# A change to a kernel

A Trainium2 kernel in raw Bass. Each change is traced through the code before it is run; then its result is given, and at the end why.

## The inputs

From the reference program:

~~~python
D_MODEL = 1024
BATCH = 1
SEQ = 256
DEPTH = 2
N_A_LAYERS = DEPTH // 2
N_B_LAYERS = DEPTH - N_A_LAYERS
CONV_WIDTH = 3
FFN_HIDDEN = -(-8 * D_MODEL // (3 * 256)) * 256
N_HEADS = 16
N_KV_GROUPS = 4
HEADS_PER_GROUP = N_HEADS // N_KV_GROUPS
HEAD_DIM = 64
L_CMP = 32
D_CMP = 16
L_SLC = 64
N_SEL = 16
WINDOW = 512
CMP_HIDDEN = 256
Q_BLOCK = 64
N_KV_SETS = 6
RMS_EPS = 1e-5
NEG_INF = -1e30
FORCE_BONUS = 1e4
DEPTH_2 = 1
ATTN_WIDTH = D_MODEL // 2
ATTN_HEAD_DIM = 64
N_ATTN_HEADS = ATTN_WIDTH // ATTN_HEAD_DIM
MLSTM_WIDTH = D_MODEL - ATTN_WIDTH
N_MLSTM_HEADS = 4
MLSTM_HEAD_DIM = MLSTM_WIDTH // N_MLSTM_HEADS
MLSTM_CHUNK = 64
CONV_WIDTH_2 = 4
DILATED_PATTERNS = ((128, 1), (512, 4), (2048, 16))
ATTN_BLOCK = 128
ATTN_SCALE = ATTN_HEAD_DIM ** -0.5
D_FF = ((8 * D_MODEL // 3 + 255) // 256) * 256
N_MOD = 6
RMS_EPS_2 = 1e-6
IN_COLS = sum(IN_SPLITS)
_drawn_inputs = setup_inputs
def setup_inputs(seed=0):
    out = dict(first_inputs(seed))
    for name, value in second_inputs(seed + 1).items():
        if name != "x":
            out[name + "_2"] = value
    return out
def setup_inputs(seed=0):
    import zlib
    import numpy as np
    out = dict(_drawn_inputs(seed))
    spreads = {}
    factors = {'kv_norm': 7.14,
     'cmp_pe_k': 8.0,
     'cmp_pe_v': 8.0,
     'b_norm': 8.0,
     'f_norm': 2.959,
     'g_mix_2': 4.337,
     'b_conv_2': 64.0,
     'b_igate_2': 200.0,
     'q_norm_g_2': 8.0,
     'k_norm_g_2': 8.0,
     'mlstm_norm_g_2': 19.65,
     'g_ffn_2': 4.078}
    for name, (base, spread) in spreads.items():
        noise = np.random.default_rng([zlib.crc32(name.encode()), seed]).standard_normal(out[name].shape)
        drawn = base * np.exp(spread * noise) if base else spread * noise
        out[name] = __import__('jax').numpy.asarray(drawn.astype(out[name].dtype))
    for name, factor in factors.items():
        out[name] = (out[name] * factor).astype(out[name].dtype)
    return out
~~~

## The kernel

This version passes the check below. Parts that the changes do not touch are left out, as marked.

~~~python
from contextlib import ExitStack
import concourse.bass as bass
from concourse import mybir
F32 = mybir.dt.float32
F32R = mybir.dt.float32r
ALU = mybir.AluOpType
ACT = mybir.ActivationFunctionType
AX_X = mybir.AxisListType.X
P = 128
T = 256
TT = T // P
D = 1024
KT = D // P
FFN = 2816
FT = FFN // P
# ... lines 16 to 40 left out
FFNS = (F0, F1, F2)
# ... lines 42 to 46 left out
def plan_chunks():
# ... lines 48 to 62 left out
    steps(F1, FT, True)
    steps(MX, 14, False)
    steps(MO, 4, False)
    steps(F2, FT, True)
    return chunks, chunk_of
CHUNKS, CHUNK_OF = plan_chunks()
def layer_kernel(nc, t, out, last_stage=7):
    ctx = ExitStack()
    def sb(name, shape, dt=F32, on=ctx):
        return on.enter_context(nc.sbuf_tensor(name, shape, dt))
    def sem(name):
        return ctx.enter_context(nc.semaphore(name))
    g_raw = sb("g_raw", [P, 2, KT, 512])
# ... lines 76 to 83 stand in the diff
    over_y.close()
    ybuf = sb("ybuf", [P, KT, T])
    gu = sb("gu", [P, 2, 2, T])
    hid_hi = sb("hid_hi", [P, 2, T], F32R)
    hid_lo = sb("hid_lo", [P, 2, T], F32R)
    rstd = sb("rstd", [P, T])
# ... lines 90 to 136 left out
    xin_hi = sb("xin_hi", [P, KT, T + 2], F32R, on=over)
    xin_lo = sb("xin_lo", [P, KT, T + 2], F32R, on=over)
# ... lines 139 to 147 left out
    qk_m = sb("qk_m", [P, KT, T], on=over)
    v_m = sb("v_m", [P, TT, 512], on=over)
    og_s = sb("og_s", [P, NM, T], on=over)
    a_col = sb("a_col", [P, TT, NM], on=over)
# ... lines 152 to 159 stand in the diff
    over_b.close()
    over_b = ExitStack()
    sb("pad_b", [P, 4096], on=over_b)
    k_dup = sb("k_dup", [P, 2, NG, T], on=over_b)
    v_tok = sb("v_tok", [P, 2, TT, T], on=over_b)
# ... lines 165 to 167 left out
    e_odd = sb("e_odd", [P, 2, 768], on=over_b)
    c_tmp = sb("c_tmp", [P, 2 * T], on=over_b)
    sb("pad_x", [P, 2 * NG * 288 - 2 * 768 - 2 * T], on=over_b)
# ... lines 171 to 181 left out
    over_b = ExitStack()
# ... lines 183 to 197 left out
    ps = ctx.enter_context(nc.psum_tensor("ps", [P, 8, 512], F32))
# ... lines 199 to 203 left out
    ada_loaded = [sem("ada_loaded0"), sem("ada_loaded1")]
# ... lines 205 to 207 left out
    g_hi_made, g_lo_made = sem("g_hi_made"), sem("g_lo_made")
    d_hi_made, d_lo_made = sem("d_hi_made"), sem("d_lo_made")
    side_hi, side_lo = sem("side_hi"), sem("side_lo")
    g_done, g_evac = sem("g_done"), sem("g_evac")
    d_done, tail_done = sem("d_done"), sem("tail_done")
    opa_hi_made, opa_made = sem("opa_hi_made"), sem("opa_made")
    opb_hi_made, opb_made = sem("opb_hi_made"), sem("opb_made")
    ahead_hi_made, ahead_lo_made = sem("ahead_hi_made"), sem("ahead_lo_made")
    xin_hi_made, xin_made = sem("xin_hi_made"), sem("xin_made")
    csil_made = sem("csil_made")
    ada_turned = sem("ada_turned")
    fold_made, cmp_tok_copied, cmp_turned = sem("fold_made"), sem("cmp_tok_copied"), sem("cmp_turned")
    ada_added, ada_summed, mod_made = sem("ada_added"), sem("ada_summed"), sem("mod_made")
    res_added = sem("res_added")
    sq_made, ss_done, rms_made = sem("sq_made"), sem("ss_done"), sem("rms_made")
# ... lines 223 to 228 stand in the diff
    kv_copied = sem("kv_copied")
    b_cmp_made, cmp_hid_done, cmp_hid_silu = sem("b_cmp_made"), sem("cmp_hid_done"), sem("cmp_hid_silu")
    kc_done, kc_made = sem("kc_done"), sem("kc_made")
    gate_done, gate_exp, gate_turned, gates_copied = (sem("gate_done"), sem("gate_exp"), sem("gate_turned"),
# ... lines 233 to 255 left out
    def pair(bank, n=T):
        return ps[:, bank, 0:2 * n].rearrange("p (a n) -> p a n", a=2)
    def evacs(g):
        return g + 1 - FT * sum(g >= f + FT for f in FFNS) - max(0, min(MO - MX_ACT, g + 1 - MX_ACT))
    def gbank(g):
        return 6 if g in (QG + 2, QG + 3, WO) else 4 + g % 4
# ... lines 262 to 282 left out
    gate_row = gu[0:48, 0, 0, :]
    vrep = gu[:, 1, :, :]
    mod_rows = (e_odd[:, 1, :], gu[:, :, :, :].rearrange("p a b t -> p (a b t)")[:, 0:768])
# ... lines 286 to 291 left out
    blk16 = small[:, 0:8]
    def c_max(q):
        return small[:, 16 + 16 * q:32 + 16 * q]
    def shift_cols(slot):
# ... lines 296 to 301 stand in the diff
    def norm_index(n):
        return n if n < 5 else n - 1
    def e_of(h):
        return (e_even if h // 2 % 2 else e_odd)[:, h % 2, :]
# ... lines 306 to 309 left out
    A_FILL = {"n0": 0, "n1": 1, "n2": 2, "attn": 3, "n5": 4, "mix": 5, "n6": 6}
    B_FILL = {"b": 4, "n3": 12}
    def piece_ready(eng, n, j):
        if n == 0:
            eng.wait_ge(x_loaded[j], 16)
        elif n in (1, 3, 6):
            eng.wait_ge(g_evac, evacs({1: AO, 3: WO, 6: MO}[n] + j))
# ... lines 317 to 321 left out
    def released(eng, c):
# ... lines 323 to 327 left out
        else:
            eng.wait_ge(g_hi_made, g + 2)
            eng.wait_ge(g_lo_made, g + 2)
# ... lines 331 to 334 left out
        for first, n, w in ((BG, 4, t["a_w_in"][0]), (AO, 4, t["a_w_out"][0]), (KV, 6, t["w_kv"]),
                            (QG, 4, t["b_w_qg"][0]), (WO, 4, t["b_w_o"][0]),
                            (MX, 14, t["w_in_2"][0]), (MO, 4, t["w_out_2"][0])):
# ... lines 338 to 351 left out
    def _(sp):
# ... lines 353 to 381 left out
        def load_ffn(f):
            c0, g0, d0, dc0 = CHUNK_OF[FFNS[f]], FFNS[f], FT * f, FT // 2 * f
            for c in range(3):
                load_g(c0 + c)
                if c == 0 and f > 0:
                    sp.wait_ge(g_done, (WO if f == 1 else MO) + 1)
                if dc0 + c >= 2:
                    sp.wait_ge(d_hi_made, 2 * (dc0 + c - 1))
                    sp.wait_ge(d_lo_made, 2 * (dc0 + c - 1))
                load_d(f, c, (dc0 + c) % 2)
            wa, wb = ffn_weights(f)
            with sp.Fori(0, 4) as i:
                for r in range(2):
                    sp.wait_ge(g_hi_made, i * 4 + (g0 + 4 + 2 * r))
                    sp.wait_ge(g_lo_made, i * 4 + (g0 + 4 + 2 * r))
                    load_pair((c0 + 3 + r) % 2, wa, wb, i * 512 + 256 * (3 + r), i * 512 + 256 * (3 + r))
                    sp.wait_ge(d_hi_made, i * 4 + (d0 + 4 + 2 * r))
                    sp.wait_ge(d_lo_made, i * 4 + (d0 + 4 + 2 * r))
# ... lines 400 to 443 left out
    def _(pool):
# ... lines 445 to 469 left out
        for a, lo, w in ((1, 0, 256), (0, 256, 128)):
# ... lines 471 to 493 left out
        for lo, w in ((0, 256), (256, 128)):
# ... lines 495 to 503 left out
        pool.tensor_tensor(fold, ident[:, 0:64], ident[:, 64:128], ALU.add).then_inc(fold_made, 1)
# ... lines 505 to 538 left out
    def _(act):
        def split_g(g):
# ... lines 541 to 544 left out
            if g >= 2:
                act.wait_ge(g_done, g - 1)
            paired = CHUNKS[c][0] == "pair"
            act.activation(part_view(g_hi, g, paired), raw_step(g), ACT.Copy).then_inc(g_hi_made, 1)
        def split_ahead(g, buf):
            c = CHUNK_OF[g]
            act.wait_ge(g_loaded[c % 2], 32 * (c // 2 + 1))
            act.activation(buf[:, :, :], raw_step(g)[:, 0:4, :], ACT.Copy).then_inc(ahead_hi_made, 1)
        def split_rest(g):
            paired = CHUNKS[CHUNK_OF[g]][0] == "pair"
            act.wait_ge(g_done, g - 1)
            act.activation(part_view(g_hi, g, paired)[:, 4:8], raw_step(g)[:, 4:8], ACT.Copy).then_inc(g_hi_made, 1)
        def gained_hi(n, j, buf, signal, gain, first=0):
            piece_ready(act, n, j)
            for k in (2 * j, 2 * j + 1):
                act.activation(buf[:, k, :], xres[:, k, :], ACT.Identity, scale=par_col(gain, first + k)).then_inc(signal, 1)
# ... lines 561 to 563 left out
        def root(n):
            act.wait_ge(ss_done, n + 1)
            e = 1 if n == 6 else 0
            act.activation(rstd[:, :], ps[:, 0, 0:T], ACT.Sqrt, scale=1.0 / D, bias=eps[:, e:e + 1]).then_inc(rms_made, 1)
        def product_and_gained(first, n, buf, signal, gain, gain_first):
            for s in range(4):
                if s < 3:
                    act.wait_ge(g_done, first + s + 1)
# ... lines 572 to 578 left out
        def hi_of_y(fills):
            for buf, signal, y0, bias in fills:
                for k in range(KT):
                    act.wait_ge(y_made, y0 + k + 1)
                    if bias is None:
                        act.activation(buf[:, k, :], ybuf[:, k, :], ACT.Copy).then_inc(signal, 1)
                    else:
                        act.activation(buf[:, k, :], ybuf[:, k, :], ACT.Identity, bias=mod_col(bias + k)).then_inc(signal, 1)
        def split_d(dslot, slot, loaded, free, j):
            act.wait_ge(d_loaded[slot], loaded)
            if free is not None:
                act.wait_ge(d_done, free)
            act.activation(d_hi[:, dslot, :], d_raw[:, slot, j, :], ACT.Copy).then_inc(d_hi_made, 1)
        def ffn(f):
            g0, d0, c0, dc0 = FFNS[f], FT * f, CHUNK_OF[FFNS[f]], FT // 2 * f
# ... lines 594 to 610 stand in the diff
                act.activation(hid_hi[:, r % 2, :], gu[:, r % 2, 1, :], ACT.Copy).then_inc(hid_hi_made, 1)
                c = dc0 + r // 2
                if not ahead or f == 2:
                    free = None if first and d0 + r < 2 else s4 + (d0 + r - 1)
                    split_d(r % 2, c % 2, i * 16 + 16 * (c // 2 + 1), free, r % 2)
                if tail:
                    split_g(g0 + 20 + r + 2)
            split_g(g0 + 2)
            if f < 2:
                for r in range(2):
                    c = dc0 + r // 2
                    split_d(r % 2, c % 2, 16 * (c // 2 + 1), None if d0 + r < 2 else d0 + r - 1, r % 2)
            root((1, 3, 6)[f])
            if f == 2:
                act.activation(small[:, 12:14], eps[:, 0:2], ACT.Silu)
            split_g(g0 + 3)
            for r in range(4):
                step(0, r, first=True, ahead=r < 2)
            with act.Fori(1, 5) as i:
                for r in range(4):
                    step(i, r)
            for r in range(2):
                step(5, r, tail=True)
# ... lines 634 to 639 left out
        for q in range(4):
# ... lines 641 to 643 left out
            for s in range(2):
                act.activation(part_view(g_hi, s, True)[:, ks], raw_step(s)[:, ks],
                               ACT.Copy).then_inc(first_hi if q < 3 else g_hi_made, 1)
        for j in range(4):
            squares(0, j)
        for h in range(2):
            ks = slice(4 * h, 4 * h + 4)
            act.wait_ge(second_loaded[h], 32)
            if h == 0:
                act.wait_ge(g_done, CV + 1)
            act.activation(part_view(g_hi, 2, True)[:, ks], raw_step(2)[:, ks],
                           ACT.Copy).then_inc(g_hi_made if h else first_hi, 1)
        split_g(CV + 3)
        root(0)
        for i in range(8):
            act.wait_ge(g_done, CV + i + 1)
            if i >= 2:
                act.wait_ge(g_evac, i - 1)
            act.activation(gu[:, i % 2, 0, :], ps[:, gbank(CV + i), 0:T], ACT.Copy).then_inc(c_copied, 1)
            if i in SPLIT_BEHIND_COPY:
                split_g(CV + SPLIT_BEHIND_COPY[i])
        act.activation(csil[:, :], par_col("c_2", 0, 8), ACT.Silu).then_inc(csil_made, 1)
        act.wait_ge(side_loaded, 64)
        act.activation(qg_hi[:, :, :], qg_raw[:, :, :], ACT.Copy).then_inc(side_hi, 1)
        act.activation(if_hi[:, :, 0:NM], if_raw[:, :, 0:NM], ACT.Copy)
        act.activation(if_hi[:, :, 32:36], if_raw[:, :, NM:2 * NM], ACT.Copy).then_inc(side_hi, 1)
        for s in range(4):
            split_g(BG + s + 2)
            act.wait_ge(g_evac, BG + s + 1)
            act.activation(opb_hi[:, 2 * s:2 * s + 2, :], ybuf[:, 2 * s:2 * s + 2, :], ACT.Copy).then_inc(opb_hi_made, 1)
# ... lines 674 to 676 left out
        if last_stage >= 3:
# ... lines 678 to 686 left out
            def pad_copies(s):
                act.wait_ge(g_evac, evacs(KV + s))
# ... lines 689 to 692 left out
                act.activation(x[HD:P, :, 0, 0:T - 1], tiles[0:HD, :, 1:T], ACT.Copy).then_inc(kv_copied, 1)
            def key_copies(s):
                act.wait_ge(g_evac, evacs(KV + s))
# ... lines 696 to 698 left out
                act.activation(k[HD:P, :, 0, :], tiles[0:HD], ACT.Copy).then_inc(kv_copied, 1)
# ... lines 700 to 705 left out
            def tokens_copy(w):
                act.wait_ge(cmp_hid_done, w + 1)
                act.activation(hid_tok(w), ps[:, w, 0:256], ACT.Copy).then_inc(cmp_tok_copied, 1)
# ... lines 709 to 711 left out
            act.activation(hid_cmp[:, 0, :, :, :].rearrange("p a g n -> p (a g n)"), ps[:, 0, 256:384],
                           ACT.Silu).then_inc(cmp_hid_silu, 1)
# ... lines 714 to 718 left out
            for a in range(2):
                src = ps[:, 1, 256 + a * 64:256 + (a + 1) * 64].rearrange("p (g n) -> p g n", g=NG)
                act.activation(vrep[:, a, :].rearrange("p (g h n) -> p g h n", g=NG, h=4),
                               src.unsqueeze(2).to_broadcast([P, NG, 4, 16]), ACT.Silu).then_inc(cmp_hid_silu, 1)
# ... lines 723 to 771 left out
        if last_stage >= 5:
# ... lines 773 to 791 left out
            def tap_conv(s):
                act.wait_ge(act_evac, s - 3)
                for a in range(2):
                    i = 2 * ((s - 5) // 2) + a
                    act.activation(qk_m[:, i, :], zpad[:, a, 1:T + 1], ACT.Identity, scale=par_col("w_conv_2", i),
                                   bias=par_col("b_conv_2", i)).then_inc(conv_tapped, 1)
# ... lines 798 to 805 left out
            def head_log(s):
                b = MX_COLS[s]
                act.wait_ge(qk_ss, s + 1)
                act.activation(ybuf[:, 2 * b:2 * b + 2, :], pair(s % 2), ACT.Ln, scale=1.0 / HD,
                               bias=eps[:, 1:2]).then_inc(qk_root, 1)
# ... lines 811 to 832 left out
            def decay_exps(heads):
                act.wait_ge(a_made, 1)
                for m in heads:
                    act.wait_ge(arg_made, m + 1)
                    act.activation(decay[:, m, 0:256], decay[:, m, 0:256], ACT.Exp, bias=a_col[:, 0, m:m + 1])
                    act.activation(decay[:, m, 256:384], decay[:, m, 256:384], ACT.Exp,
                                   bias=a_col[:, 1, m:m + 1]).then_inc(decay_made, 1)
# ... lines 840 to 903 left out
        if last_stage >= 6:
# ... lines 905 to 920 left out
            act.activation(l_den[:, :], ps[:, gbank(MO + 2), 0:T], ACT.Square).then_inc(den_sq, 1)
# ... lines 922 to 925 left out
            for m in range(NM):
                act.wait_ge(mix_made, m + 1)
                act.activation(opa_hi[:, 4 + m, :], mix[:, m, :], ACT.Copy).then_inc(opa_hi_made, 1)
            act.wait_ge(lss_done, 4)
            for g in (F2, F2 + 1):
                c = CHUNK_OF[g]
                act.wait_ge(g_loaded[c % 2], 32 * (c // 2 + 1))
                act.activation(part_view(g_hi, g, True)[:, 0:4], raw_step(g)[:, 0:4], ACT.Copy).then_inc(ahead_hi_made, 1)
            act.wait_ge(mod_made, 2)
            for s in range(5):
                if s < 4:
                    act.wait_ge(g_done, MO + s + 1)
# ... lines 938 to 941 left out
                if s >= 1:
                    piece_ready(act, 6, s - 1)
                    for k in (2 * s - 2, 2 * s - 1):
                        act.activation(xin_hi[:, k, 0:T], xres[:, k, :], ACT.Identity,
                                       scale=gmod[:, 8 + k:9 + k]).then_inc(xin_hi_made, 1)
# ... lines 947 to 957 left out
    def _(dve):
# ... lines 959 to 963 left out
        def split_g(g):
# ... lines 965 to 967 left out
            dve.wait_ge(g_hi_made, g + 1)
            dve.tensor_tensor(part_view(g_lo, g, paired), raw_step(g), part_view(g_hi, g, paired).bitcast(F32),
                              ALU.subtract).then_inc(g_lo_made, 1)
# ... lines 971 to 974 left out
        def split_rest(g):
            paired = CHUNKS[CHUNK_OF[g]][0] == "pair"
            dve.wait_ge(g_hi_made, g + 1)
            dve.tensor_tensor(part_view(g_lo, g, paired)[:, 4:8], raw_step(g)[:, 4:8],
                              part_view(g_hi, g, paired)[:, 4:8].bitcast(F32), ALU.subtract).then_inc(g_lo_made, 1)
# ... lines 980 to 1005 left out
        def gained_lo(j, hi, lo, hi_signal, hi0, lo_signal, gain, first=0):
            for k in (2 * j, 2 * j + 1):
                dve.wait_ge(hi_signal, hi0 + k + 1)
                dve.scalar_tensor_tensor(out=lo[:, k, :], in0=xres[:, k, :], scalar=par_col(gain, first + k),
                                         in1=hi[:, k, :].bitcast(F32), op0=ALU.mult,
                                         op1=ALU.subtract).then_inc(lo_signal, 1)
        def invert_rms(n):
            dve.wait_ge(rms_made, n + 1)
            own(dve.reciprocal(rstd[:, :], rstd[:, :]))
        def fill_a(fill, gain, bias=None):
            return (opa_hi, opa_lo, opa_hi_made, 8 * A_FILL[fill], opa_made, gain, bias)
        def split_d(dslot, slot, n, j):
# ... lines 1018 to 1028 stand in the diff
                else:
                    dve.wait_ge(ada_added, i * 8 + 48 * f + k)
                    ins = dve.scalar_tensor_tensor(out=acc, in0=raw, scalar=csil[:, k:k + 1], in1=acc,
                                                   op0=ALU.mult, op1=ALU.add)
                ins.then_inc(ada_added, 1)
        def make_mod(half):
            n, rows32 = 24 * half, mod_rows[half]
            dve.wait_ge(ada_summed, half + 1)
# ... lines 1037 to 1039 left out
            dve.wait_ge(ada_turned, half + 1)
            sums = rows32.rearrange("p (c m) -> p c m", m=32)[:, :, 0]
            own(dve.tensor_tensor(mod[:, n:n + 24], sums, par_col("b_ada_2", n, 24), ALU.add))
            dve.scalar_tensor_tensor(out=gmod[:, 8 * half:8 * half + 8], in0=mod[:, n + 8:n + 16], scalar=1.0,
                                     in1=par_col("g_ffn_2" if half else "g_mix_2", 0, 8),
                                     op0=ALU.add, op1=ALU.mult).then_inc(mod_made, 1)
        def ffn(f, norm, follow=None):
            g0, d0, c0, dc0 = FFNS[f], FT * f, CHUNK_OF[FFNS[f]], FT // 2 * f
            def step(i, r, tail=False, ahead=False):
                s4 = i * 4
                g, u = gu[:, r % 2, 0, :], gu[:, r % 2, 1, :]
# ... lines 1051 to 1059 stand in the diff
                    dve.tensor_tensor(u, g, u, ALU.mult).then_inc(hid_made, 1)
                else:
                    dve.scalar_tensor_tensor(out=u, in0=u, scalar=shift_cols(r % 2)[:, 1:2], in1=g,
                                             op0=ALU.add, op1=ALU.mult).then_inc(hid_made, 1)
                if not tail and not ahead:
                    c = c0 + (r + 2) // 2
# ... lines 1066 to 1071 stand in the diff
                c = dc0 + r // 2
                if not ahead or f == 2:
                    split_d(r % 2, c % 2, s4 + (d0 + r + 1), r % 2)
                elif r == 0:
                    split_d(1, c % 2, d0 + 2, 1)
                if tail and r == 0:
# ... lines 1078 to 1086 stand in the diff
            invert_rms(norm)
            for r in range(4):
                step(0, r, ahead=r < 2)
            if f == 1:
                dve.wait_ge(mod_made, 1)
                own(dve.tensor_tensor(gmod[:, 0:8], gmod[:, 0:8], par_col("final_norm", 0, 8), ALU.mult))
                own(dve.tensor_scalar(q_gain, par_col("q_norm_g_2"), HD ** -0.5, None, ALU.mult))
            with dve.Fori(1, 5) as i:
                for r in range(4):
                    step(i, r)
            for r in range(2):
                step(5, r, tail=True)
            for k in range(KT if f == 2 else 0):
                if k < 6:
                    dve.wait_ge(tail_done, 6 + k // 2 + 1)
                else:
                    dve.wait_ge(d_done, d0 + FT)
                dve.scalar_tensor_tensor(out=xres[:, k, :], in0=pair(k // 2)[:, k % 2, :], scalar=mod_col(40 + k),
                                         in1=xres[:, k, :], op0=ALU.mult, op1=ALU.add).then_inc(res_added, 1)
            for j in range(4 if f < 2 else 0):
                if j < 3:
                    dve.wait_ge(tail_done, 3 * f + j + 1)
                else:
                    dve.wait_ge(d_done, d0 + FT)
                x = xres[:, 2 * j:2 * j + 2, :]
                dve.tensor_tensor(x, pair(j), x, ALU.add).then_inc(res_added, 1)
# ... lines 1113 to 1116 left out
        def evac(ins, g):
            ins.then_inc(g_evac, 1)
            dve.wait_ge(g_evac, evacs(g))
        dve.wait_ge(par_loaded, 16)
        for q in range(4):
# ... lines 1122 to 1124 left out
            for s in range(2):
                if q < 3:
                    dve.wait_ge(first_hi, 2 * q + s + 1)
                else:
                    dve.wait_ge(g_hi_made, s + 1)
                dve.tensor_tensor(part_view(g_lo, s, True)[:, ks], raw_step(s)[:, ks],
                                  part_view(g_hi, s, True)[:, ks].bitcast(F32),
                                  ALU.subtract).then_inc(first_lo if q < 3 else g_lo_made, 1)
# ... lines 1133 to 1157 left out
        for s in range(4):
            y = ybuf[:, 2 * s:2 * s + 2, :]
            own(dve.tensor_tensor(y, y, rstd[:, :].unsqueeze(1).to_broadcast([P, 2, T]), ALU.mult))
            dve.wait_ge(g_done, BG + s + 1)
# ... lines 1162 to 1164 left out
            dve.wait_ge(opb_hi_made, s + 1)
            dve.tensor_tensor(opb_lo[:, 2 * s:2 * s + 2, :], y, opb_hi[:, 2 * s:2 * s + 2, :].bitcast(F32),
                              ALU.subtract).then_inc(opb_made, 1)
        split_g(AO + 1)
        def add_product(first, *operand):
            hi, lo, hi_signal, hi0, lo_signal, gain, gain_first = operand
            for s in range(4):
                if s == 3:
                    gained_lo(2, hi, lo, hi_signal, hi0, lo_signal, gain, gain_first)
                dve.wait_ge(g_done, first + s + 1)
# ... lines 1175 to 1191 left out
        if last_stage >= 3:
# ... lines 1193 to 1202 left out
            def cmp_blocks(w):
                pe = par_col("cmp_pe_v" if w else "cmp_pe_k", 0, 16)
                for q in range(2):
                    x = x_cmp[:, w, :, 16 * q:16 * q + 256].rearrange("p g (n l two) -> p l g n two", l=8, two=2)
                    e = pe[:, 8 * q:8 * q + 8].unsqueeze(2).unsqueeze(3).to_broadcast([P, 8, NG, 16])
                    dve.tensor_tensor(b_cmp[:, 8 * q:8 * q + 8, :, :], x[:, :, :, :, 0], e, ALU.add).then_inc(b_cmp_made, 1)
# ... lines 1209 to 1283 left out
            def shift(h):
                dve.wait_ge(scored, h + 1)
                dve.wait_ge(bias_made, h + 1)
                for a, b, lo, w in SOFTMAX:
                    i = 4 * (h % 2) + 2 * a + b
                    src = ps[:, 2 * (h % 2) + (1 - a), b * w:(b + 1) * w]
                    bias = bias_h[:, h % 2, 0:256] if a else bias_h[:, h % 2, 256:384]
# ... lines 1291 to 1496 left out
        if last_stage >= 6:
# ... lines 1498 to 1518 left out
            dve.scalar_tensor_tensor(out=l_root[:, :], in0=l_den[:, :], scalar=1e-6 * P, in1=ps[:, gbank(MO + 3), 0:T],
                                     op0=ALU.mult, op1=ALU.add).then_inc(lms_made, 1)
# ... lines 1521 to 1535 left out
            for s in range(5):
                if s < 3:
                    split_rest(MO + s + 2)
                if s < 4:
                    dve.wait_ge(g_done, MO + s + 1)
# ... lines 1541 to 1546 left out
                if s == 1:
                    dve.wait_ge(xin_hi_made, 1)
                    dve.tensor_tensor(xin_lo[:, :, T:T + 2], mod[:, 24:32].unsqueeze(2).to_broadcast([P, KT, 2]),
                                      xin_hi[:, :, T:T + 2].bitcast(F32), ALU.subtract)
                for k in ((), (0, 1), (), (2, 3), (4, 5, 6, 7))[s]:
                    dve.wait_ge(xin_hi_made, k + 1)
                    dve.scalar_tensor_tensor(out=xin_lo[:, k, 0:T], in0=xres[:, k, :], scalar=gmod[:, 8 + k:9 + k],
                                             in1=xin_hi[:, k, 0:T].bitcast(F32), op0=ALU.mult,
                                             op1=ALU.subtract).then_inc(xin_made, 1)
# ... lines 1556 to 1562 left out
    def _(pe):
        def g_step(g, hi, lo, ready, tokens_out=False, waited=False, ks=range(KT), first_half=None, ahead=None,
                   hi_ready=None, late_lo=False):
            slot = g % 2
            b = gbank(g)
            if not waited and ks[0] == 0:
                pe.wait_ge(g_hi_made, g + 1)
                if not late_lo:
                    pe.wait_ge(g_lo_made, g + 1)
                if g >= 4:
                    g_free(g - 4)
            passes = ((0, 2), (1,)) if hi_ready else ((0, 1), (2,)) if late_lo else ((0, 1, 2),)
            for i, products in enumerate(passes):
                if late_lo and i == 1:
                    pe.wait_ge(g_lo_made, g + 1)
                for k in ks:
                    if hi_ready and i == 0:
                        hi_ready(k)
                    elif hi_ready or i == 0:
                        ready(k)
                    if first_half is not None:
                        hi, lo = first_half if k < 4 else (opa_hi, opa_lo)
                    w_hi, w_lo = (w[:, k, :] for w in ahead) if ahead else (w[:, slot, k, :] for w in (g_hi, g_lo))
                    sides = ((w_hi, hi), (w_hi, lo), (w_lo, hi))
                    for a in range(2):
                        for n in products:
                            wt, xt = sides[n][0], sides[n][1][:, k, :]
                            st = dict(start=(k == 0 and n == 0 and (a == 0 or g >= F2)),
                                      stop=(k == KT - 1 and n == passes[-1][-1]), skip_group_check=True)
                            if g >= F2:
                                mm = pe.matmul(gate_and_up(g)[:, a, 0:T + 2], wt[:, a * P:(a + 1) * P], xt, **st)
                            elif tokens_out:
                                mm = pe.matmul(pair(b)[:, a, :], xt[:, a * P:(a + 1) * P], wt, **st)
                            else:
# ... lines 1597 to 1606 stand in the diff
                return
            pe.wait_ge(g_evac, evacs(g))
        def no_wait(k):
            pass
        def filled(signal, before, per=1):
            return lambda k: pe.wait_ge(signal, before + k // per + 1)
        def a_filled(fill):
            return filled(opa_made, 8 * A_FILL[fill])
        def a_hi_filled(fill):
            return filled(opa_hi_made, 8 * A_FILL[fill])
        def sum_squares(n):
            pe.wait_ge(sq_added, norm_index(n) + 1)
            parts = 1 if n < 4 else 2
# ... lines 1620 to 1622 left out
        def ada_rows(half):
            pe.wait_ge(ada_added, 48 * (half + 1))
# ... lines 1625 to 1633 left out
        def both_squares():
# ... lines 1635 to 1637 left out
                for k in (2 * j, 2 * j + 1):
                    mm = pe.matmul(ps[:, 0, 0:T], gain_sq[:, k, :], ybuf[:, k, :], start=(k == 0), stop=(k == KT - 1))
            mm.then_inc(ss_done, 1)
            pe.wait_ge(sq_added, 5)
# ... lines 1642 to 1654 stand in the diff
                pe.wait_ge(d_lo_made, i * 4 + (d0 + r + 1))
                pe.wait_ge(hid_lo_made, i * 4 + (d0 + r + 1))
                for a in range(KT):
                    for n, (w, x) in enumerate(((d_hi, hid_hi), (d_hi, hid_lo), (d_lo, hid_hi))):
                        mm = pe.matmul(pair(a // 2)[:, a % 2, :], w[:, r % 2, a * P:(a + 1) * P], x[:, r % 2, :],
                                       start=(s == 0 and a % 2 == 0 and n == 0), stop=(s == FT - 1 and n == 2),
                                       skip_group_check=True)
                    if s == FT - 1 and a in (1, 3, 5):
# ... lines 1663 to 1677 stand in the diff
            with pe.Fori(1, 5) as i:
                for r in range(4):
                    both(i, r, None)
            d_step(5, 0, 20)
            d_step(5, 1, 21)
        pe.wait_ge(consts, c_basic)
        unread(18)
        def by_quarter(s, q):
            def ready(k):
                if k == 2 * q:
                    if q < 3:
                        pe.wait_ge(first_hi, 2 * q + s + 1)
                        pe.wait_ge(first_lo, 2 * q + s + 1)
                    else:
                        pe.wait_ge(g_hi_made, s + 1)
                        pe.wait_ge(g_lo_made, s + 1)
                if s == 0:
                    pe.wait_ge(opa_made, k + 1)
            return ready
        for q in range(4):
            for s in range(2):
                g_step(CV + s, opa_hi, opa_lo, by_quarter(s, q), waited=True, ks=range(2 * q, 2 * q + 2))
        sum_squares(0)
        def third_step(k):
            if k == 0:
                pe.wait_ge(first_hi, 7)
            if k == 4:
                pe.wait_ge(g_hi_made, 3)
        g_step(CV + 2, opa_hi, opa_lo, third_step, waited=True, late_lo=True)
        for s in range(3, 8):
            g_step(CV + s, opa_hi, opa_lo, no_wait, late_lo=True)
        for s in range(4):
            g_step(BG + s, opa_hi, opa_lo, no_wait, late_lo=True)
        for s in range(4):
            if s == 0:
                g_step(AO, opb_hi, opb_lo, filled(opb_made, 0, 2), hi_ready=filled(opb_hi_made, 0, 2))
# ... lines 1714 to 1720 stand in the diff
                pe.wait_ge(b_cmp_made, 2 * w + 2)
                pe.wait_ge(g_loaded[c % 2], 32 * (c // 2 + 1))
                for l in range(16):
                    q = 64 * (l % 2)
                    mm = pe.matmul(ps[q:q + 64, w, 0:256], b_cmp[:, l, :, :].rearrange("p g n -> p (g n)"),
                                   w1_view(c % 2)[:, l, :], start=(l < 2), stop=(l >= 14), skip_group_check=True)
                mm.then_inc(cmp_hid_done, 1)
            def cmp_turn(w):
                pe.wait_ge(fold_made, 1)
                pe.wait_ge(cmp_tok_copied, w + 1)
                for a in range(2):
                    mm = pe.matmul(ps[:, w, 256 + 64 * a:320 + 64 * a], hid_tok(w)[:, a * P:(a + 1) * P], fold,
                                   start=True, stop=True, skip_group_check=True)
                mm.then_inc(cmp_turned, 1)
            for s in range(6):
                if s == 0:
                    g_step(KV, opa_hi, opa_lo, a_filled("n2"), hi_ready=a_hi_filled("n2"))
                else:
                    g_step(KV + s, opa_hi, opa_lo, no_wait, tokens_out=s in (3, 5), late_lo=True)
                if s == 1:
                    sum_squares(2)
                if s == 2:
                    pe.wait_ge(g_evac, evacs(KV))
# ... lines 1744 to 1773 left out
            pe.wait_ge(g_evac, evacs(KV + 4))
            for k in range(KT):
                pe.wait_ge(opb_made, B_FILL["b"] + k + 1)
# ... lines 1777 to 1780 left out
            g_step(QG, opb_hi, opb_lo, no_wait)
# ... lines 1782 to 1788 left out
            pe.wait_ge(g_evac, evacs(KV + 5))
# ... lines 1790 to 1800 left out
            def query_units(first, n):
                for u in range(first, first + n):
# ... lines 1803 to 1805 left out
                    if u == KT:
                        pe.wait_ge(g_evac, evacs(QG + 2))
                    g_step(s, opb_hi, opb_lo, no_wait, ks=range(k, k + 1))
# ... lines 1809 to 1827 left out
            def values(j):
# ... lines 1829 to 1840 left out
                for e in range(2):
                    pe.matmul(ps[HD * e:HD * e + HD, 7, 0:T], vc_blk[:, 2 * j + e, :], pct[:, j // 4, :],
                              start=False, stop=True, skip_group_check=True).then_inc(pv_done, 1)
            pe.wait_ge(g_evac, evacs(QG))
            pe.wait_ge(ada_turned, 1)
            scores(0)
            g_step(QG + 1, opb_hi, opb_lo, no_wait, ks=range(5))
            scores(1)
            g_step(QG + 1, opb_hi, opb_lo, no_wait, ks=range(5, KT))
            query_units(0, 3)
            pe.wait_ge(kc_made, 4)
            pe.wait_ge(g_evac, evacs(QG + 1))
# ... lines 1853 to 1874 left out
            pe.wait_ge(g_evac, evacs(QG + 2))
# ... lines 1876 to 1878 left out
            pe.wait_ge(g_evac, evacs(QG + 3))
# ... lines 1880 to 1905 left out
            out_units(0, 7, 1)
            out_units(1, 2, 6)
            for s in (2, 3):
                if s == 2:
# ... lines 1910 to 1916 stand in the diff
            for a, lo, w in ((1, 0, 256), (0, 256, 128)):
                for i, r in ((0, 4), (1, 16)):
                    mm = pe.matmul(ps[:, 1, lo:lo + w], comb[0:r, i, a * P:(a + 1) * P], comb[0:r, i, 0:w],
                                   start=(i == 0), stop=(i == 1))
            mm.then_inc(comb_done, 1)
            unread(5)
            def gate_inputs():
                pe.wait_ge(rms_made, 6)
                for k in range(KT):
                    for n, (w, x) in enumerate(((if_hi, opa_hi), (if_hi, opa_lo), (if_lo, opa_hi))):
# ... lines 1927 to 1984 left out
            for s in range(14):
                if s == 0:
                    g_step(MX, opa_hi, opa_lo, a_filled("n5"), hi_ready=a_hi_filled("n5"))
                else:
                    g_step(MX + s, opa_hi, opa_lo, no_wait, tokens_out=s in MX_V, late_lo=True)
# ... lines 1990 to 2029 left out
        if last_stage >= 6:
            def mix_step(s, ks, ahead=None):
                g_step(MO + s, None, None, a_filled("mix") if s == 0 else no_wait, ks=ks, first_half=(dil_hi, dil_lo),
                       waited=ahead is not None, ahead=ahead)
# ... lines 2034 to 2037 left out
            def lstm_sums(heads):
                for m in heads:
                    pe.wait_ge(ls_made, m + 1)
                    for s in range(2):
                        mm = pe.matmul(ps[:, m, s * P:T], v_m[:, s, m * P:(m + 1) * P],
                                       decay[:, m, 256 * s:256 + 128 * s], start=(s == 0), stop=(s == 1),
                                       skip_group_check=True)
                    mm.then_inc(num_done, 1)
                for s in range(2):
                    for m in heads:
                        mm = pe.matmul(ps[32 * m:32 * m + 32, gbank(MO + 2), s * P:T], ones[:, 0:32],
                                       decay[:, m, 256 * s:256 + 128 * s], start=(s == 0), stop=(s == 1),
                                       skip_group_check=True)
# ... lines 2051 to 2084 left out
            mix_step(3, range(4), (mo3_hi, mo3_lo))
            mix_step(0, range(4, 8))
            mix_step(1, range(4, 8))
            for s in (2, 3):
                pe.wait_ge(g_hi_made, MO + s + 1)
# ... lines 2090 to 2096 stand in the diff
    return a.reshape(-1, P)
def kernel(**inputs):
    import numpy as np
    import concourse.bacc as bacc
# ... lines 2101 to 2123 left out
~~~

## The check

Each version is built for the chip and then run in the instruction-level simulator with its race detector on. The run must end, and the outputs must be finite and agree with the reference within bounds. A version can fail by a data race, a semaphore race, a deadlock, NaN or inf, wrong values, a read of memory that it has not written, or a refusal by the build. The simulator fills memory that was never written with NaN and refuses most reads of bytes that still belong to an earlier tile.

## Change 1, to the kernel above

~~~diff
--- before.py
+++ after.py
@@ -76,8 +76,8 @@
     g_hi = sb("g_hi", [P, 2, KT, 256], F32R)
     g_lo = sb("g_lo", [P, 2, KT, 256], F32R)
     xres = sb("xres", [P, KT, T])
-    opa_hi = sb("opa_hi", [P, KT, T], F32R)
-    opa_lo = sb("opa_lo", [P, KT, T], F32R)
+    opa = sb("opa", [P, KT, 2 * T], F32R)
+    opa_hi, opa_lo = opa[:, :, 0:T], opa[:, :, T:2 * T]
     over_y = ExitStack()
     mo3_hi = sb("mo3_hi", [P, 4, T], F32R, on=over_y)
     mo3_lo = sb("mo3_lo", [P, 4, T], F32R, on=over_y)
@@ -152,8 +152,8 @@
     sb("pad_a", [P, 8192 - 7168 - 8], on=over)
     ctx.push(over)
     over_b = ExitStack()
-    opb_hi = sb("opb_hi", [P, KT, T], F32R, on=over_b)
-    opb_lo = sb("opb_lo", [P, KT, T], F32R, on=over_b)
+    opb = sb("opb", [P, KT, 2 * T], F32R, on=over_b)
+    opb_hi, opb_lo = opb[:, :, 0:T], opb[:, :, T:2 * T]
     d_raw = sb("d_raw", [P, 2, 2, D], on=over_b)
     d_hi = sb("d_hi", [P, 2, D], F32R, on=over_b)
     d_lo = sb("d_lo", [P, 2, D], F32R, on=over_b)
@@ -223,6 +223,7 @@
     y_made = sem("y_made")
     sq_added, ms_made = sem("sq_added"), sem("ms_made")
     c_copied = sem("c_copied")
+    cross_copied, gu_summed = sem("cross_copied"), sem("gu_summed")
     gu_made, gate_scaled, k_copied, r_turned = sem("gu_made"), sem("gate_scaled"), sem("k_copied"), sem("r_turned")
     silu_made, hid_made, hid_hi_made, hid_lo_made = (sem("silu_made"), sem("hid_made"),
                                                      sem("hid_hi_made"), sem("hid_lo_made"))
@@ -296,6 +297,7 @@
         return small[:, 48 + 2 * slot:50 + 2 * slot]
     def gate_and_up(g):
         return ps[:, 4 + 2 * (g % 2):6 + 2 * (g % 2), :]
+    HI_COLS, LO_COLS, BOTH_COLS = slice(0, T), slice(T, 2 * T), slice(0, 2 * T)
     def kv_tiles(s):
         return gu[:, s % 4 // 2 if s >= 2 else s, :, :]
     q_gain = small[:, 8:9]
@@ -594,17 +596,27 @@
             def step(i, r, tail=False, first=False, ahead=False):
                 s4 = i * 4
                 g = gu[:, r % 2, 0, :]
-                act.wait_ge(gu_made, s4 + (d0 + r + 1))
+                def silu():
+                    act.wait_ge(gu_made, s4 + (d0 + r + 1))
+                    if f < 2:
+                        act.activation(g, g, ACT.Silu).then_inc(silu_made, 1)
+                    else:
+                        act.activation(g, g, ACT.Silu, bias=shift_cols(r % 2)[:, 0:1]).then_inc(silu_made, 1)
                 if f < 2:
-                    act.activation(g, g, ACT.Silu).then_inc(silu_made, 1)
+                    act.wait_ge(g_done, s4 + (g0 + r + 1))
+                    if not first or d0 + r >= 2:
+                        act.wait_ge(hid_lo_made, s4 + (d0 + r - 1))
+                    act.activation(gu[:, r % 2, :, :], gate_and_up(r)[:, :, T:2 * T], ACT.Copy).then_inc(cross_copied, 1)
                 else:
-                    act.activation(g, g, ACT.Silu, bias=shift_cols(r % 2)[:, 0:1]).then_inc(silu_made, 1)
+                    silu()
                 if not tail and not ahead:
                     c = c0 + (r + 2) // 2
                     act.wait_ge(g_loaded[c % 2], i * 32 + 32 * (c // 2 + 1))
                     act.wait_ge(g_done, s4 + (g0 + r + 1))
                     act.activation(part_view(g_hi, g0 + r, True), raw_cols(c % 2, r % 2, True),
                                    ACT.Copy).then_inc(g_hi_made, 1)
+                if f < 2:
+                    silu()
                 act.wait_ge(hid_made, s4 + (d0 + r + 1))
                 if not first or d0 + r >= 2:
                     act.wait_ge(d_done, s4 + (d0 + r - 1))
@@ -1018,11 +1030,12 @@
             dve.wait_ge(d_hi_made, n)
             dve.tensor_tensor(d_lo[:, dslot, :], d_raw[:, slot, j, :], d_hi[:, dslot, :].bitcast(F32),
                               ALU.subtract).then_inc(d_lo_made, 1)
-        def ada_pair(f, i, q):
+        def ada_pair(f, i, q, parts=(0, 1)):
             m0 = 24 * f + q
-            dve.wait_ge(ada_loaded[q % 2], i * 32 + 16 * (m0 // 2 + 1))
             acc = ada_acc[:, bass.ds(i * 512 + 3072 * f, 512)]
-            for half in range(2):
+            for half in parts:
+                if half == 0:
+                    dve.wait_ge(ada_loaded[q % 2], i * 32 + 16 * (m0 // 2 + 1))
                 k, raw = 2 * q + half, ada_raw[:, q % 2, half, :]
                 if k == 0:
                     ins = dve.tensor_scalar(acc, raw, csil[:, 0:1], None, ALU.mult)
@@ -1051,9 +1064,17 @@
                 dve.wait_ge(g_done, s4 + (g0 + r + 1))
                 if f == 2:
                     dve.tensor_copy(shift_cols(r % 2).unsqueeze(2), gate_and_up(r)[:, :, T:T + 1])
-                product = gate_and_up(r)[:, :, 0:T] if f == 2 else pair(gbank(g0 + r))
+                product = gate_and_up(r)[:, :, 0:T]
+                if f < 2:
+                    dve.wait_ge(cross_copied, s4 + (d0 + r + 1))
+                    dve.tensor_tensor(gu[:, r % 2, :, :], product, gu[:, r % 2, :, :], ALU.add).then_inc(gu_summed, 1)
+                    dve.wait_ge(gu_summed, s4 + (d0 + r + 1))
+                    product = gu[:, r % 2, :, :]
                 dve.tensor_tensor(gu[:, r % 2, :, :], product,
                                   rstd[:, :].unsqueeze(1).to_broadcast([P, 2, T]), ALU.mult).then_inc(gu_made, 1)
+                with_ada = f < 2 and not tail and not ahead
+                if with_ada:
+                    ada_pair(f, i, r, (0,))
                 dve.wait_ge(gu_made, s4 + (d0 + r + 1))
                 dve.wait_ge(silu_made, s4 + (d0 + r + 1))
                 if f < 2:
@@ -1066,6 +1087,8 @@
                     dve.wait_ge(g_hi_made, s4 + (g0 + r + 3))
                     dve.tensor_tensor(part_view(g_lo, g0 + r, True), raw_cols(c % 2, r % 2, True),
                                       part_view(g_hi, g0 + r, True).bitcast(F32), ALU.subtract).then_inc(g_lo_made, 1)
+                if with_ada:
+                    ada_pair(f, i, r, (1,))
                 dve.wait_ge(hid_hi_made, s4 + (d0 + r + 1))
                 dve.tensor_tensor(hid_lo[:, r % 2, :], u, hid_hi[:, r % 2, :].bitcast(F32),
                                   ALU.subtract).then_inc(hid_lo_made, 1)
@@ -1078,9 +1101,6 @@
                     split_g(g0 + 22)
                 elif ahead and r == 0:
                     split_g(g0 + 3)
-                if f < 2:
-                    if not tail and not ahead:
-                        ada_pair(f, i, r)
             split_g(g0 + 2)
             if f < 2:
                 split_d(0, dc0 % 2, d0 + 1, 0)
@@ -1597,10 +1617,35 @@
                                 mm = pe.matmul(pair(b)[:, a, :], wt[:, a * P:(a + 1) * P], xt, **st)
             if ks[-1] == KT - 1:
                 mm.then_inc(g_done, 1)
+        def product(g, parts, x, k, cols, start=False):
+            for a in range(2):
+                mm = pe.matmul(gate_and_up(g)[:, a, cols], parts[:, g % 2, k, a * P:(a + 1) * P], x[:, k, cols],
+                               start=start, stop=(k == KT - 1), skip_group_check=True)
+            return mm
+        def opening_step(g, x, hi_ready, ready):
+            pe.wait_ge(g_hi_made, g + 1)
+            pe.wait_ge(g_lo_made, g + 1)
+            pe.wait_ge(g_evac, evacs(g - 3))
+            for k in range(KT):
+                hi_ready(k)
+                product(g, g_hi, x, k, HI_COLS, start=(k == 0))
+                product(g, g_lo, x, k, HI_COLS)
+            for k in range(KT):
+                ready(k)
+                mm = product(g, g_hi, x, k, LO_COLS)
+            mm.then_inc(g_done, 1)
+        def wide_step(g, x, n):
+            pe.wait_ge(g_hi_made, n)
+            for k in range(KT):
+                product(g, g_hi, x, k, BOTH_COLS, start=(k == 0))
+            pe.wait_ge(g_lo_made, n)
+            for k in range(KT):
+                mm = product(g, g_lo, x, k, HI_COLS)
+            mm.then_inc(g_done, 1)
         def g_free(g):
             for f, first in enumerate(FFNS):
                 if first <= g < first + FT:
-                    pe.wait_ge(hid_made, FT * f + g - first + 1)
+                    pe.wait_ge(gu_summed, FT * (f + 1))
                     return
             if MX_ACT <= g < MO:
                 pe.wait_ge(act_evac, g - MX_ACT + 1)
@@ -1642,13 +1687,16 @@
             for k in range(2):
                 mm = pe.matmul(ps[:, 4, 0:T], ones[:, :], gu[:, 1, k, :], start=(k == 0), stop=(k == 1))
             mm.then_inc(ss_done, 1)
-        def ffn(f, norm, hi, lo, ready, hi_ready):
+        def ffn(f, norm, x, ready, hi_ready):
             g0, d0 = FFNS[f], FT * f
-            g_step(g0, hi, lo, ready, hi_ready=hi_ready)
             if f == 2:
+                g_step(g0, xin_hi, xin_lo, ready, hi_ready=hi_ready)
                 sum_squares(norm)
-            g_step(g0 + 1, hi, lo, no_wait, late_lo=True)
-            if f < 2:
+                g_step(g0 + 1, xin_hi, xin_lo, no_wait, late_lo=True)
+            else:
+                opening_step(g0, x, hi_ready, ready)
+                pe.wait_ge(g_evac, evacs(g0 - 1))
+                wide_step(g0 + 1, x, g0 + 2)
                 sum_squares(norm)
             def d_step(i, r, s):
                 pe.wait_ge(d_hi_made, i * 4 + (d0 + r + 1))
@@ -1663,15 +1711,14 @@
                         mm.then_inc(tail_done, 1)
                 mm.then_inc(d_done, 1)
             def both(i, r, s):
-                pe.wait_ge(g_hi_made, i * 4 + (g0 + r + 3))
-                pe.wait_ge(g_lo_made, i * 4 + (g0 + r + 3))
                 if f == 2:
+                    pe.wait_ge(g_hi_made, i * 4 + (g0 + r + 3))
+                    pe.wait_ge(g_lo_made, i * 4 + (g0 + r + 3))
                     pe.wait_ge(gu_made, i * 4 + (d0 + r + 1))
-                elif s is None or s >= 2:
-                    pe.wait_ge(hid_made, i * 4 + (d0 + r - 1))
+                    g_step(g0 + r + 2, xin_hi, xin_lo, no_wait, waited=True)
                 else:
-                    g_free(g0 + s + 2 - 4)
-                g_step(g0 + r + 2, hi, lo, no_wait, waited=True)
+                    pe.wait_ge(gu_summed, i * 4 + (d0 + r + 1))
+                    wide_step(g0 + r + 2, x, i * 4 + (g0 + r + 3))
                 d_step(i, r, s)
             for r in range(4):
                 both(0, r, r)
@@ -1714,7 +1761,7 @@
             else:
                 g_step(AO + s, opb_hi, opb_lo, no_wait, late_lo=True)
         if last_stage >= 2:
-            ffn(0, 1, opa_hi, opa_lo, a_filled("n1"), a_hi_filled("n1"))
+            ffn(0, 1, opa, a_filled("n1"), a_hi_filled("n1"))
         if last_stage >= 3:
             def cmp_hidden(w):
                 c = CHUNKS.index(("cmp", w))
@@ -1910,7 +1957,7 @@
                     pe.wait_ge(g_evac, evacs(WO))
                 g_step(WO + s, opa_hi, opa_lo, no_wait, late_lo=True)
         if last_stage >= 4:
-            ffn(1, 3, opb_hi, opb_lo, filled(opb_made, B_FILL["n3"]), filled(opb_hi_made, B_FILL["n3"]))
+            ffn(1, 3, opb, filled(opb_made, B_FILL["n3"]), filled(opb_hi_made, B_FILL["n3"]))
         if last_stage >= 5:
             both_squares()
             pe.wait_ge(consts, c_comb)
@@ -2090,7 +2137,7 @@
                 pe.wait_ge(g_lo_made, MO + s + 1)
                 mix_step(s, range(4, 8))
         if last_stage >= 7:
-            ffn(2, 6, xin_hi, xin_lo, filled(xin_made, 0), filled(xin_hi_made, 0))
+            ffn(2, 6, None, filled(xin_made, 0), filled(xin_hi_made, 0))
     return ctx
 _OUT = (P, KT, T)
 def feature_rows(a):
~~~

### Trace

1. The diff, hunk by hunk.
- `opa`, `opb`: each hi/lo pair becomes one `[P, KT, 512]` F32R tensor with two views.
- New semaphores `cross_copied` and `gu_summed`; column slices are added.
- ACT step, f<2: new copy of PSUM columns T:2T into `gu`, and silu moves behind the g_hi split.
- `ada_pair` gains `parts`; its load wait sits under half 0.
- DVE step, f<2: sum of PSUM and `gu`, then the rstd multiply. The ada halves move up within the step.
- PE: `product`, `opening_step`, `wide_step`. `g_free` now waits on `gu_summed`.
- PE `ffn`/`both`: f<2 uses the wide steps in banks 4+2*(g%2) and the next one; f=2 keeps `g_step`.
- The three `ffn` calls change their arguments.

2. Space and views. The old pair held 2·8·256·4 = 16384 bytes per partition, and the new tensor holds 8·512·4 = 16384. `pad_b` [P, 4096] is also 16384 bytes, so `k_dup` still starts behind opb. Printed users such as `opa_hi[:, 4 + m, :]` and `opb_hi[:, 2*s:2*s+2, :]` index only, which a strided view allows. Hidden users that might flatten these tensors are not printed.

3. Step numbering. CV has 8 steps, BG 4 and AO 4, so F0=16. KV 6, QG 4 and WO 4 follow, so F1=52. MX 14 and MO 4 give F2=92. All are even, so `gate_and_up(r)` on ACT/DVE and `gate_and_up(g0+r)` on PE name the same banks, and `parts[:, g % 2, ...]` is the slot that `part_view(g_hi, g0 + r, True)` refills.

4. Matmul legality and flags. `BOTH_COLS` moves 512 columns into one 2 KiB bank, exactly the limit of 512 fp32. In `wide_step`, k=0 starts each bank a once, covering all 512 columns; g_lo then adds into 0:256. In `opening_step` only the first g_hi product per bank has start. Does the LO pass read stale sums at k=0, with no start? The Trainium skill's PSUM page says that start clears bits across the whole bank, and that a write without it overwrites where the bit is clear. Columns 256:512 were cleared and not written since, so k=0 overwrites and k=1..7 add. The later g_lo products in 0:256 have no start.

5. Arithmetic. Columns 0:T hold W_hi·x_hi + W_lo·x_hi, and columns T:2T hold W_hi·x_lo. The DVE sum gives the three former products. Its operands are one PSUM tensor and one SBUF tensor, so only one input comes from PSUM.

6. Banks entering f=0. Step 16 takes banks 4 and 5, last used by AO steps 12 and 13. `evacs(g - 3)` = evacs(13) = 14 covers both. Step 17 takes 6 and 7 and waits evacs(15)=16, all of AO. DVE evacuates steps 14 and 15 from 6 and 7 while PE writes 4 and 5: different banks.

7. Banks entering f=1. gbank(48)=6, gbank(49)=5, gbank(50)=6, gbank(51)=7. Step 52 takes 4 and 5 and waits evacs(49)=50-22=28, which frees 5. Bank 4 is where step 52 wrote before, behind the weaker evacs(48). Step 53 waits evacs(51)=30, which closes 6 and 7.

8. Steady reuse. Step g0+2 overwrites the banks of g0. `both(0,0)` waits `gu_summed >= d0+1`. That increment follows DVE's PSUM read, which follows `cross_copied >= d0+1`, completion of ACT's read. Middle trip i=2, r=1: PE waits d0+10, while ACT and DVE signal step index 9 as d0+10. Last, i=4, r=3: PE waits d0+20 for g0+21, and n = 16+g0+6 = g0+22. Do ACT and DVE read one bank together? `dve.wait_ge(cross_copied, s4 + (d0 + r + 1))` stands before the sum, so those reads are ordered.

9. Can ACT's copy overwrite `gu` still in use? For r>=2 it waits `hid_lo_made >= s4+d0+r-1`, the last DVE read of step r-2's u. ACT's own hid_hi read precedes that, because DVE waited `hid_hi_made`. The product's read of g completed before ACT passed `hid_made`. At r=0 and 1 of f=0 there is no such wait, and earlier uses of `gu` must be over. ACT passes `root` before any step: its `ss_done` wait is behind PE's `sq_added` wait, and so behind DVE's earlier reads of `gu`. At f=1 the wait is d0-1=21 for r=0, already met, and `root` closes it again.

10. DVE in-place chain. The sum is followed by `dve.wait_ge(gu_summed, ...)` on its own completion before the multiply. ACT's silu waits `gu_made`. Both new semaphores have one incrementing engine and reach 22, then 44, matching d0=22 for f=1.

11. Weights. ACT splits into slot r%2 after `g_done >= s4+g0+r+1`, when step g0+r has been read. g_done sits on the last matmul, and matmuls complete in program order. In step(0,2) g_hi_made becomes g0+5; PE's n for g0+4 is g0+5, and DVE waits g0+5.

12. Does silu behind the split close a cycle through `g_loaded`? Step(1,0) needs chunk c0+3. SP loads it after g_hi/g_lo g0+4 (DVE step(0,0)) and d count d0+2. Step(1,2) needs c0+4, behind d0+4 and g0+6, made in step(0,3). Step(2,0) needs c0+5, behind d0+6 and g0+8, made in step(1,1). Each load depends on steps at least two earlier, so no cycle appears.

13. PE against ACT/DVE. both(0,2) waits gu_summed d0+3. DVE step 2 needs g_done g0+3 (from both(0,0)) and ACT's copy, which needs hid_lo_made d0+1. hid_hi of step 2 waits d_done d0+1, issued in both(0,0). The sum comes before that wait, so there is progress. DVE's g_lo for g0+4 needs silu and g_hi, neither behind PE's current wait.

14. Ada halves. Half 0 waits the load; half 1 follows on the same queue and waits `ada_added` for half 0. Both keep k order. Half 0 now comes before this step's g_lo and d_lo; would the ada load wait on those? The ada load lines are left out. The printed SP waits name counts made in steps r=3 and r=1, and leave room. It stays an unseen risk.

15. After the FFN. `g_free` for KV gives gu_summed 22, and for MX 44; both are reached by the tail steps, which also sum. No `g_step` call asks `g_free` about an f=2 step, since its loop passes `waited=True` and its opening two ask about MO. `both_squares` writes bank 4 after sq_added 5, past the tail sum. For f=2 the step calls `silu()` at once, as before.

16. Weighing. No printed line yields a fault. The riskiest new access is ACT's copy into `gu` and its read of a bank that DVE also reads. It is closed by the `hid_lo_made` wait, by `root`, and by the `cross_copied` wait before the sum. The remaining doubts are the hidden ada loads and hidden uses of the views. The forecast is that the version passes.

Verdict before the run: it passes the check (chance of passing: 83 in 100).

### Result

The version passed the check. It also gave the right result on a Trainium2 chip.

## Why change 1 passed

A near version failed with a data race:

~~~text
PsumBankConflict: PSUM bank conflict (core 0): Activation READ(ps) and the earlier PE WRITE(ps) both use PSUM bank 4, partitions 0-31, and nothing orders them: the earlier instruction is PE instruction #899 and engine Activation is only synchronized with PE instructions through #884.
Prior Instruction I-4685 :  PE Matmult out=[dt.float32@ps_set+2048:[[4096, 128], [1, 256]]] in=[dt.float32r@opa_set+3584:[[4096, 128], [1, 256]], dt.float32r@g_lo_set+1792:[[4096, 128], [1, 128]]] start_tensor_calc=False stop_tensor_calc=True tile_size=(128, 128) tile_position=(0, 0) 
[cut]
~~~

From that version to this one (the hunks that bear on the fault; 7 others are left out):

~~~diff
--- before.py
+++ after.py
@@ -224,5 +224,5 @@
     sq_added, ms_made = sem("sq_added"), sem("ms_made")
     c_copied = sem("c_copied")
-    cross_done, cross_copied, gu_summed = sem("cross_done"), sem("cross_copied"), sem("gu_summed")
+    cross_copied, gu_summed = sem("cross_copied"), sem("gu_summed")
     gu_made, gate_scaled, k_copied, r_turned = sem("gu_made"), sem("gate_scaled"), sem("k_copied"), sem("r_turned")
     silu_made, hid_made, hid_hi_made, hid_lo_made = (sem("silu_made"), sem("hid_made"),
@@ -597,14 +597,17 @@
                 s4 = i * 4
                 g = gu[:, r % 2, 0, :]
+                def silu():
+                    act.wait_ge(gu_made, s4 + (d0 + r + 1))
+                    if f < 2:
+                        act.activation(g, g, ACT.Silu).then_inc(silu_made, 1)
+                    else:
+                        act.activation(g, g, ACT.Silu, bias=shift_cols(r % 2)[:, 0:1]).then_inc(silu_made, 1)
                 if f < 2:
-                    act.wait_ge(cross_done, s4 + (d0 + r + 1))
+                    act.wait_ge(g_done, s4 + (g0 + r + 1))
                     if not first or d0 + r >= 2:
                         act.wait_ge(hid_lo_made, s4 + (d0 + r - 1))
                     act.activation(gu[:, r % 2, :, :], gate_and_up(r)[:, :, T:2 * T], ACT.Copy).then_inc(cross_copied, 1)
-                act.wait_ge(gu_made, s4 + (d0 + r + 1))
-                if f < 2:
-                    act.activation(g, g, ACT.Silu).then_inc(silu_made, 1)
                 else:
-                    act.activation(g, g, ACT.Silu, bias=shift_cols(r % 2)[:, 0:1]).then_inc(silu_made, 1)
+                    silu()
                 if not tail and not ahead:
                     c = c0 + (r + 2) // 2
@@ -1627,16 +1630,13 @@
                 hi_ready(k)
                 product(g, g_hi, x, k, HI_COLS, start=(k == 0))
-                if k < KT - 1:
-                    product(g, g_lo, x, k, HI_COLS)
+                product(g, g_lo, x, k, HI_COLS)
             for k in range(KT):
                 ready(k)
                 mm = product(g, g_hi, x, k, LO_COLS)
-            mm.then_inc(cross_done, 1)
-            product(g, g_lo, x, KT - 1, HI_COLS).then_inc(g_done, 1)
+            mm.then_inc(g_done, 1)
         def wide_step(g, x, n):
             pe.wait_ge(g_hi_made, n)
             for k in range(KT):
-                mm = product(g, g_hi, x, k, BOTH_COLS, start=(k == 0))
-            mm.then_inc(cross_done, 1)
+                product(g, g_hi, x, k, BOTH_COLS, start=(k == 0))
             pe.wait_ge(g_lo_made, n)
             for k in range(KT):
~~~

The easiest place to break is ACT's new read of `gate_and_up(r)[:, :, T:2 * T]`. PE's g_lo products write columns 0:T of those same banks. The skill's PSUM page decides it: two engines collide on one bank × quadrant even at disjoint columns, so ACT must wait until the bank's last matmul is done.

Here ACT waits `act.wait_ge(g_done, s4 + (g0 + r + 1))`. In `wide_step`, `g_done` sits on the last g_lo product, and in `opening_step` on the last `LO_COLS` product, which comes after every g_lo product. Matmuls complete in program order.

The near version had ACT wait on `cross_done`, which `wide_step` incremented after the g_hi pass, before the g_lo pass. Its message names an ACT read against a PE write in bank 4. The operand is `g_lo_set+1792` = 7·256, the k=7, a=0, slot 0 product with `opa_set+3584` = 7·512. Sixteen g_lo matmuls follow the increment; the fifteenth after #884 is #899, so the pair is likely an even `wide_step` of FFN 0. `opening_step` also signalled before its last g_lo product.

DVE's read comes after both `g_done` and `cross_copied`. PE reuses a bank only after `gu_summed`. The near version was not run on a chip.

The trace in hindsight. The forecast was right. Step 8 orders ACT's read before DVE's and before PE's reuse. Step 11 notes that g_done sits on the last matmul, but only for the weight slot. No step quotes ACT's g_done wait as what keeps its PSUM read off PE's g_lo writes, and step 16 leaves it out of the closing lines, so the main risk was closed only in part. The F0=16, F1=52, F2=92, evacs(49)=28 and 22/44 counts hold on recount. Step 2 on hidden uses of the views and step 14 on the ada loads rested on left-out lines; the pass shows neither breaks this version.

To carry over. When a second engine starts reading part of a PSUM bank × quadrant that PE fills in several passes, with no PE wait for that read between them, check that its wait is on the last matmul into that bank × quadrant, not on the last matmul of the columns it reads.
